# A change to a kernel

A Trainium2 kernel in raw Bass. Each change is traced through the code before it is run; then its result is given, and at the end why.

## The inputs

From the reference program:

~~~python
D_MODEL = 1024
BATCH = 1
SEQ = 256
DEPTH = 2
N_A_LAYERS = DEPTH // 2
N_B_LAYERS = DEPTH - N_A_LAYERS
N_DENSE = (DEPTH + 1) // 2
N_MOE = DEPTH // 2
RMS_EPS = 1e-6
A_HEADS = 4
A_INNER = D_MODEL
A_HEAD_DIM = A_INNER // A_HEADS
A_CONV = 4
A_CHUNK = 64
B_HEADS = 16
B_HEAD_DIM = D_MODEL // B_HEADS
B_KV_GROUPS = 4
B_REP = B_HEADS // B_KV_GROUPS
CMP_LEN = 32
CMP_STRIDE = 16
CMP_HIDDEN = 256
SEL_BLOCK = 64
SEL_TOPN = 16
WINDOW = 512
NSA_Q_BLOCK = 32
FORCED_SCORE = 1e4
FFN_DENSE = 2816
N_EXPERTS = 8
TOP_K = 2
FFN_EXPERT = 3584
FFN_TOKEN_BLOCK = 128
kernel_name = "yoco_mlstm_nsa_moe_block"
_drawn_inputs = setup_inputs
def setup_inputs(seed: int = 0) -> dict:
    key = jax.random.key(seed)
    ks = jax.random.split(key, 24)
    f32 = jnp.float32
    def nrm(k, shape, s):
        return jax.random.normal(k, shape, f32) * s
    D = D_MODEL
    HD = B_HEADS * B_HEAD_DIM
    GD = B_KV_GROUPS * B_HEAD_DIM
    i_bias = nrm(ks[4], (N_A_LAYERS, A_HEADS), 0.1)
    f_bias = jnp.linspace(3.0, 6.0, A_HEADS, dtype=f32)[None, :] + nrm(ks[5], (N_A_LAYERS, A_HEADS), 0.1)
    return {
        "x": nrm(ks[0], (BATCH, SEQ, D), 1.0),
        "norm_mix": 1.0 + nrm(ks[1], (DEPTH, D), 0.02),
        "norm_ffn": 1.0 + nrm(ks[2], (DEPTH, D), 0.02),
        "a_w_in": nrm(ks[3], (N_A_LAYERS, D, 4 * A_INNER + 2 * A_HEADS), D ** -0.5),
        "a_b_gate": jnp.concatenate([i_bias, f_bias], axis=-1),
        "a_conv": nrm(ks[6], (N_A_LAYERS, A_CONV, 2 * A_INNER), A_CONV ** -0.5),
        "a_norm_h": 1.0 + nrm(ks[7], (N_A_LAYERS, A_INNER), 0.02),
        "a_w_out": nrm(ks[8], (N_A_LAYERS, A_INNER, D), A_INNER ** -0.5),
        "norm_kv": 1.0 + nrm(ks[9], (D,), 0.02),
        "b_w_kv": nrm(ks[10], (D, 6 * GD), D ** -0.5),
        "b_cmp_pos": nrm(ks[11], (CMP_LEN, 2, B_HEAD_DIM), 0.02),
        "b_cmp_w1": nrm(ks[12], (2, CMP_LEN * B_HEAD_DIM, CMP_HIDDEN), (CMP_LEN * B_HEAD_DIM) ** -0.5),
        "b_cmp_w2": nrm(ks[13], (2, CMP_HIDDEN, B_HEAD_DIM), CMP_HIDDEN ** -0.5),
        "b_w_q": nrm(ks[14], (N_B_LAYERS, D, HD + 3 * B_HEADS), D ** -0.5),
        "b_b_gate": nrm(ks[15], (N_B_LAYERS, 3 * B_HEADS), 0.02),
        "b_w_out": nrm(ks[16], (N_B_LAYERS, HD, D), HD ** -0.5),
        "f_w_gu": nrm(ks[17], (N_DENSE, D, 2 * FFN_DENSE), D ** -0.5),
        "f_w_down": nrm(ks[18], (N_DENSE, FFN_DENSE, D), FFN_DENSE ** -0.5),
        "m_router": nrm(ks[19], (N_MOE, D, N_EXPERTS), D ** -0.5),
        "m_w_gu": nrm(ks[20], (N_MOE, N_EXPERTS, D, 2 * FFN_EXPERT), D ** -0.5),
        "m_w_down": nrm(ks[21], (N_MOE, N_EXPERTS, FFN_EXPERT, D), FFN_EXPERT ** -0.5),
        "norm_final": 1.0 + nrm(ks[22], (D,), 0.02),
    }
def setup_inputs(seed=0):
    import zlib
    import numpy as np
    out = dict(_drawn_inputs(seed))
    spreads = {}
    factors = {'norm_kv': 2.724, 'b_cmp_pos': 3.321, 'b_b_gate': 5.025, 'norm_final': 2.824}
    for name, (base, spread) in spreads.items():
        noise = np.random.default_rng([zlib.crc32(name.encode()), seed]).standard_normal(out[name].shape)
        drawn = base * np.exp(spread * noise) if base else spread * noise
        out[name] = __import__('jax').numpy.asarray(drawn.astype(out[name].dtype))
    for name, factor in factors.items():
        out[name] = (out[name] * factor).astype(out[name].dtype)
    return out
~~~

## The kernel

This version passes the check below. Parts that the changes do not touch are left out, as marked.

~~~python
import concourse.bass as bass
from concourse import mybir
from contextlib import ExitStack
P = 128
D, T = 1024, 256
NT, KD = T // P, D // P
HA, DA = 4, 256
HB, DB, G, R = 16, 64, 4, 4
NC_, CL, CS = 15, 32, 16
CH = 256
FD, NE, FE = 2816, 8, 3584
EPS = 1e-6
# ... lines 13 to 35 left out
C_END = C_WS + KD * WS
def trunk(nc, x, packed, wts, moe, norm_ffn1, norm_final, out):
# ... lines 38 to 51 left out
    w_hi, _ = sb("w_hi", [P, SPLIT, SLOT], FR)
    w_lo, _ = sb("w_lo", [P, RAW, SLOT], FR, raw_at)
    xs, _ = sb("xs", [P, NT, D])
    xn, xn_at = sb("xn", [P, NT, D])
    ht_hi, ht_at = sb("ht_hi", [P, KD, T], FR)
    ht_lo, _ = sb("ht_lo", [P, KD, T], FR)
    at_hi, a0 = sb("at_hi", [P, 22 * T], FR)
    at_lo, _ = sb("at_lo", [P, 22 * T], FR)
    arena_end = edge[0]
    sg, sg_at = sb("sg", [P, NT, 512])
    av, _ = sb("av", [P, NT, 512])
    pk, pk_at = sb("pk", [P, C_END])
    ws_hi, _ = sb("ws_hi", [P, KD, WS + NE], FR)
    ws_lo, _ = sb("ws_lo", [P, KD, WS], FR)
    ident, _ = sb("ident", [P, P])
    tri_mask, tri_at = sb("tri_mask", [P, T])
    small, small_at = sb("small", [P, 512])
    sel_oh, _ = sb("sel_oh", [P, NT, P], FR)
    slot_iota, _ = sb("slot_iota", [P, P])
    rows, _ = sb("rows", [4, 8, T], F32, sg_at)
    o = a0
    qk, _ = sb("qk", [P, 16, T], F32, o); o += 16 * T * 4
    va, _ = sb("va", [P, NT, HA, DA + 1], F32, o); o += NT * HA * (DA + 1) * 4
    og, _ = sb("og", [P, NT, D], F32, o); o += NT * D * 4
    wd, _ = sb("wd", [P, HA, 384], F32, o); o += HA * 384 * 4
    pd, _ = sb("pd", [P, 2, 384], F32, o); o += 2 * 384 * 4
    nsel, _ = sb("nsel", [4, HA, P], F32, o); o += HA * P * 4
    assert o <= arena_end
    o = a0
    kt, _ = sb("kt", [P, 2, G, T], F32, o); o += 2 * G * T * 4
    vv, _ = sb("vv", [P, NT, 2, G * DB], F32, o); o += NT * 2 * G * DB * 4
    qt, _ = sb("qt", [P, 8, T], F32, o); o += 8 * T * 4
    ct_at = o
    ct, _ = sb("ct", [P, 2, G, T], F32, o); o += 2 * G * T * 4
    xf_at = o
    xf, _ = sb("xf", [P, XW], F32, o); o += (XW * 4 + 31) // 32 * 32
    hidt, _ = sb("hidt", [P, 2, 2, G * NC_], F32, o); o += 4 * G * NC_ * 4
    vbd, _ = sb("vbd", [P, G, R * DB], F32, o); o += G * R * DB * 4
    dat, _ = sb("dat", [P, NT, T], F32, o); o += NT * T * 4
    att, _ = sb("att", [P, 2, 2, 32], F32, o); o += 128 * 4
    gat, _ = sb("gat", [P, NT, 48], F32, o); o += 96 * 4
    coef, _ = sb("coef", [P, 2, 32], F32, o); o += 64 * 4
    assert o <= arena_end, (o, arena_end)
    xc_hi, _ = sb("xc_hi", [P, XW], FR, ct_at)
    xc_lo, _ = sb("xc_lo", [P, XW], FR, sg_at)
    hid, _ = sb("hid", [G * NC_, 2, CH], F32, small_at)
    sc, _ = sb("sc", [P, SC, 512], F32, xf_at)
    ptg = [sb("pt_even", [P, 4, R, P], F32, sg_at)[0], sb("pt_odd", [P, 4, R, P], F32, ct_at)[0]]
    pc, _ = sb("pc", [P, HB, 32], F32, small_at)
    hg_hi, _ = sb("hg_hi", [P, NT, D], FR, a0 + 28 * P * 4)
    hg_lo, _ = sb("hg_lo", [P, NT, D], FR, a0 + 22 * T * 4 + 28 * P * 4)
    junk, _ = sb("junk", [P, NT, D], F32, a0)
    pct, _ = sb("pct", [P, NT, 512], F32, xn_at)
    rows_g, _ = sb("rows_g", [P, D], F32, xn_at)
    y_hi, _ = sb("y_hi", [P, D], FR, xn_at)
    y_lo, _ = sb("y_lo", [P, D], FR, xn_at + D * 4)
    g1b, _ = sb("g1b", [P, D], F32, sg_at)
    gfb, _ = sb("gfb", [P, D], F32, ht_at)
    dcb, dcb_at = sb("dcb", [P, NT, HB, NC_])
    cval, _ = sb("cval", [P, NT, NC_])
    ones, _ = sb("ones", [P, P])
    tri1, _ = sb("tri1", [P, P])
    tri8, _ = sb("tri8", [P, NE, NE])
    at_b, hk_at = sb("at_b", [P, 28 * P], FR)
    selt, _ = sb("selt", [P, 2, 2 * P], FR)
    gcol, _ = sb("gcol", [P, 2])
    hk_hi, _ = sb("hk_hi", [P, KD, T], FR, hk_at)
    hk_lo, _ = sb("hk_lo", [P, KD, T], FR, hk_at + KD * T * 4)
    assert KD * T * 8 <= (28 + 4) * P * 4
    iot, _ = sb("iot", [P, NE])
    tab, _ = sb("tab", [1, 32], I32)
    posj, _ = sb("posj", [P, NT, COLS])
    gatej, _ = sb("gatej", [P, NT, COLS])
    consts, _ = sb("consts", [P, 4])
    stats, _ = sb("stats", [P, 64])
    cmx, _ = sb("cmx", [P, 2, HB])
    kc, _ = sb("kc", [P, G, 48])
    big8, _ = sb("big8", [P, 2, NT * NE * NE], F32, dcb_at)
    lgt, _ = sb("lgt", [P, NT, P], F32, dcb_at)
    rt, _ = sb("rt", [P, 16, NT * NE])
    picks, _ = sb("picks", [P, 12, NE], F32, dcb_at)
    pwork, _ = sb("pwork", [P, NT, 8, NE], F32, dcb_at + 12 * NE * 4)
    sgt, _ = sb("sgt", [P, 2, 4 * CAP_B], F32, pk_at)
    avt, _ = sb("avt", [P, 2, 4 * CAP_B], F32, pk_at + 8 * CAP_B * 4)
    fold, _ = sb("fold", [P, CAP_B], F32, tri_at)
    assert edge[0] <= nc.sbuf_usable_end, edge[0]
    B = [ctx.enter_context(nc.psum_tensor(f"bank{i}", [P, 512], F32)) for i in range(8)]
# ... lines 139 to 149 left out
    s_sq, s_rstd, s_xn = sem("squares_summed"), sem("rstd_ready"), sem("xn_ready")
    s_xt, s_hth, s_htl = sem("transposed"), sem("ht_hi_ready"), sem("ht_lo_ready")
# ... lines 152 to 166 left out
    s_w2, s_kc = sem("compressed"), sem("compressed_copied")
# ... lines 168 to 187 left out
    FF0, DN0, KV0, W10, VV0, BO0, N0 = 20, 42, 53, 59, 65, 67, 71
# ... lines 189 to 218 left out
    def _(sp):
# ... lines 220 to 257 left out
        for n in range(4):
# ... lines 259 to 261 left out
            sp.dma_start(out[0, t * P:(t + 1) * P, w], xn[:, t, w]).then_inc(s_out, 16)
        sp.wait_ge(s_out, 16 * 4)
    @block.gpsimd
    def _(pool):
# ... lines 266 to 271 left out
        step(g.memset(ident[:], 0.0))
        step(g.affine_select(out=ident[:], in_=ident[:], compare_op=ALU.not_equal, fill=1.0, base=0,
# ... lines 274 to 348 left out
    def _(act):
        a = nc.scalar.activation
        done = [0]
        def split_to(m):
            while done[0] <= min(m, N0 - 1 + TURN):
                n = done[0]
                act.wait_ge(landed[n % RAW], 16 * (n // RAW + 1))
                if n >= SPLIT:
                    act.wait_ge(s_used, n - SPLIT + 1)
                a(w_hi[:, n % SPLIT, :], raw[:, n % RAW, :], ACT.Copy).then_inc(s_hi, 1)
                done[0] += 1
# ... lines 360 to 367 left out
        def square(i, t, updates=None, dst=xn):
# ... lines 369 to 373 left out
        def squares(i, updates=None, dst=xn):
            for t in range(NT):
                square(i, t, updates, dst)
        def tile_high(t, gain, base, banks, pairs=range(4)):
            for b in pairs:
                act.wait_ge(s_xt, base + 4 * t + b + 1)
# ... lines 380 to 383 left out
        def ht_high(p, gain, base, dst=ht_hi, banks=(0, 1, 2, 3)):
            for b in range(4):
                act.wait_ge(s_xt, base + b + 1)
# ... lines 387 to 392 left out
        split_to(0)
        act.wait_ge(s_pk, 16)
        ht_high(0, 0, 0)
        a(ws_hi[:, :, 0:WS], pk[:, C_WS:C_END].rearrange("p (k n) -> p k n", k=KD), ACT.Copy).then_inc(s_wshi, 1)
# ... lines 397 to 406 left out
        for s in range(8):
            split_to(s + AHEAD)
# ... lines 409 to 417 left out
        split_to(V0 + AHEAD)
# ... lines 419 to 423 left out
        for c in range(2):
            split_to(V0 + 2 * c + 1 + AHEAD)
# ... lines 426 to 433 left out
        def head_out(h):
            act.wait_ge(s_den, h + 1)
            for t in range(NT):
                a(xn[:, t, h * DA:(h + 1) * DA], num_banks(h)[t][:, 0:DA], ACT.Copy,
                  scale=stats[:, 52 + t:53 + t]).then_inc(s_hs, 1)
            for t in range(NT):
                act.wait_ge(s_hs, 2 * h + t + 1)
                col = 36 + 4 * (h // 2) + 2 * (h % 2) + t
                a(wd[:, h, 0:DA], xn[:, t, h * DA:(h + 1) * DA], ACT.Square,
                  accum_out=stats[:, col:col + 1]).then_inc(s_hq, 1)
                act.wait_ge(s_hq, 2 * h + t + 1)
        for h in range(HA):
            if h == 3:
                head_out(3)
            split_to(O0 + h + AHEAD)
# ... lines 449 to 452 left out
        split_to(WO0 + AHEAD - 1)
# ... lines 454 to 456 left out
        split_to(FF0 + 1)
# ... lines 458 to 460 left out
        split_to(FF0 + 2)
        tile_high(1, 2, 12, (4, 5, 6, 7), (2, 3))
        square(1, 1, 0)
        def act_high(bank, dst, n):
            act.wait_ge(s_tp, n)
            a(dst, bank, ACT.Copy).then_inc(s_tph, 1)
        def dense_high(c):
            for b in range(2 if c < 5 else 1):
                act_high(B[4 + b][:, :], at_hi[:, (4 * c + 2 * b) * T:(4 * c + 2 * b + 2) * T], 2 * c + b + 1)
        for c in range(6):
            n = FF0 + 4 * c
            width = 512 if c < 5 else 256
            split_to(n + (1 if c < 5 else 0) + AHEAD)
# ... lines 474 to 481 left out
            split_to(n + (3 if c < 5 else 1) + AHEAD)
        dense_high(5)
        split_to(KV0 - 1 + AHEAD)
# ... lines 485 to 487 left out
        for i in range(4):
            split_to(KV0 + i + AHEAD)
            act.wait_ge(s_used, KV0 + i + 1)
            bank = B[4 + i % 2]
            lower = bank[0:64, :].rearrange("p (b t) -> p b t", b=2)
# ... lines 493 to 502 left out
        def q_copied(i):
            split_to(Q_SLOT[i] + AHEAD)
# ... lines 505 to 509 left out
        for c in range(2):
            split_to(W10 + 2 * c + 1 + AHEAD)
# ... lines 512 to 522 left out
        for odd in range(2):
            rows_ = slice(64 * odd, 64 * odd + 64)
            a(kc[rows_, :, 32 * odd:32 * odd + NC_], B[5][rows_, 0:G * NC_].rearrange("p (g n) -> p g n", g=G),
              ACT.Copy).then_inc(s_kc, 1)
        for r in range(R):
            a(vbd[32 * r:32 * r + NC_, :, r * DB:(r + 1) * DB],
              B[6][0:NC_, 0:G * DB].rearrange("p (g d) -> p g d", g=G), ACT.Copy).then_inc(s_kc, 1)
        split_to(BO0 + 1)
# ... lines 531 to 561 left out
        for n in range(2 * HB):
# ... lines 563 to 577 left out
            if n in (24, 26):
                split_half(BO0 + 2, n == 26)
        head_t(2 * HB - 1)
        group_high(2 * G - 2)
        split_to(BO0 + 3)
        group_high(2 * G - 1)
        act.dma_start(g1b[:], norm_ffn1.partition_broadcast(P).rearrange("p a d -> p (a d)")).then_inc(s_g1b, 16)
        split_to(N0 + 1)
        def gained_high(t):
            act.wait_ge(s_hgx, t + 1)
            a(hg_hi[:, t, :], xn[:, t, :], ACT.Copy).then_inc(s_hgh, 1)
# ... lines 589 to 593 left out
        a(xn[:, 1, 0:512], xs[:, 1, 0:512], ACT.Square, accum_out=stats[:, 20:21]).then_inc(s_sqh, 1)
        act.wait_ge(s_xu, 12)
        a(xn[:, 1, 512:D], xs[:, 1, 512:D], ACT.Square, accum_out=stats[:, 13:14]).then_inc(s_sq, 1)
# ... lines 597 to 602 left out
        split_to(N0 + 2)
        gained_high(1)
        split_to(N0 - 1 + TURN)
        def gathered_rows(h, bank, n):
            act.wait_ge(s_ga, n + h + 1)
            a(rows_g[:, h * 512:(h + 1) * 512], bank[:, :], ACT.Copy).then_inc(s_gr, 1)
        def gathered_high(h, bank, n, kind):
            first, width = (0, P) if kind == 0 else (4, CAP_B)
            act.wait_ge(s_gt, n + h + 1)
            a(ht_hi[:, first + 2 * h:first + 2 * h + 2, :].rearrange("p k (o t) -> p (k o) t", o=2)[:, :, 0:width],
              bank[:, :].rearrange("p (k t) -> p k t", k=4)[:, :, 0:width], ACT.Copy).then_inc(s_gah, 1)
# ... lines 614 to 622 left out
        def phase(i, first, up, up_plus, down, gather, gather_job):
# ... lines 624 to 635 left out
            def high_a(c, plus):
                act.wait_ge(s_tp, (i + plus) * 7 + (11 + c + 1))
                a(at_hi[:, 4 * c * P:(4 * c + 4) * P], B[4 + c % 2][:, :], ACT.Copy).then_inc(s_tph, 1)
# ... lines 639 to 730 left out
    def _(dve):
        v = nc.vector
        done, ch = [0], [0]
        def split_to(m):
            while done[0] <= min(m, N0 - 1 + TURN):
                n = done[0]
                dve.wait_ge(s_hi, n + 1)
                v.tensor_tensor(w_lo[:, n % RAW, :], raw[:, n % RAW, :], w_hi[:, n % SPLIT, :].bitcast(F32),
                                ALU.subtract).then_inc(s_lo, 1)
                done[0] += 1
# ... lines 741 to 751 left out
        def normed_tile(i, t):
            dve.wait_ge(s_rstd, NT * i + t + 1)
            v.tensor_scalar(xn[:, t, :], xs[:, t, :], stats[:, 4 * i + 2 + t:4 * i + 3 + t], None,
                            ALU.mult).then_inc(s_xn, 1)
# ... lines 756 to 793 left out
        small_weights = pk[:, C_WS:C_END].rearrange("p (k n) -> p k n", k=KD)
# ... lines 795 to 810 left out
        for s in range(8):
            split_to(s + AHEAD)
# ... lines 813 to 831 left out
        split_to(V0 + AHEAD - 1)
# ... lines 833 to 837 left out
        split_to(O0 + AHEAD - 1)
# ... lines 839 to 856 left out
        for h in range(HA):
            if h + 1 < HA:
                weighted(h + 1)
            if h < 3:
                split_to(O0 + h + AHEAD)
            inv_den(h)
        for b in range(2):
            dve.wait_ge(s_hr, b + 1)
            for t in range(NT):
                dve.wait_ge(s_oc, 2 * b + t + 1)
                for h in (2 * b, 2 * b + 1):
                    xv = xn[:, t, h * DA:(h + 1) * DA]
# ... lines 869 to 871 left out
                    if h == 3:
                        dve.wait_ge(s_dc, ch[0])
                        ins.then_inc(s_xn, 1)
# ... lines 875 to 879 left out
        split_to(FF0 + 1)
        residual(0, (4, 5, 6, 7), FF0 - 1, range(2))
        tile_low(2, 0, 2, (0, 1, 2, 3))
        residual(0, (4, 5, 6, 7), FF0 - 1, (2,))
        tile_low(2, 1, 2, (4, 5, 6, 7), (0, 1))
        residual(0, (4, 5, 6, 7), FF0 - 1, (3,))
        split_to(FF0 + 2)
        tile_low(2, 1, 2, (4, 5, 6, 7), (2, 3))
        def dense_low(c):
            for b in range(2 if c < 5 else 1):
                dve.wait_ge(s_tph, 2 * c + b + 1)
                dst = slice((4 * c + 2 * b) * T, (4 * c + 2 * b + 2) * T)
                v.tensor_tensor(at_lo[:, dst], B[4 + b][:, :], at_hi[:, dst].bitcast(F32), ALU.subtract).then_inc(s_tpl, 1)
        for c in range(6):
            n = FF0 + 4 * c
            width = 512 if c < 5 else 256
            split_to(n + (1 if c < 5 else 0) + AHEAD)
            if c:
                dense_low(c - 1)
            split_to(n + (3 if c < 5 else 1) + AHEAD)
            for t in range(NT):
                tile_ready(dve, s_u, c, t, n + (3 if c < 5 else 1))
                dve.wait_ge(s_silu, 2 * c + t + 1)
                if c:
                    dve.wait_ge(s_tp, 2 * c)
                v.scalar_tensor_tensor(av[:, t, 0:width], B[2 + t][:, 0:width], stats[:, 6 + t:7 + t], sg[:, t, 0:width],
                                       ALU.mult, ALU.mult).then_inc(s_mul, 1)
        dense_low(5)
        split_to(KV0 - 2 + AHEAD)
        residual(1, (0, 1, 2, 3), KV0 - 1)
        normed(2)
        ht_low(3, 3, hk_hi, hk_lo)
        ht_low(4, 4)
        def token_blocks():
            for c in range(2):
                dve.wait_ge(s_kva, 2 * c + 2)
                dve.wait_ge(s_kvd, 2 * c + 2)
                dst = xf[:, 960 * c:960 * c + 960].rearrange("p (j n) -> p j n", j=16)
                for g in range(G):
                    src = ct[:, c, g, :]
                    blocks = bass.AP(src.tensor, src.offset, [list(src.ap[0]), [2, 16], [CS, NC_]])
                    pos = pk[:, C_POS + 16 * c:C_POS + 16 * c + 16].rearrange("p (j o) -> p j o", o=1).broadcast_to([P, 16, NC_])
                    ins = v.tensor_tensor(dst[:, :, g * NC_:(g + 1) * NC_], blocks, pos, ALU.add)
                    if g == G - 1:
                        dve.wait_ge(s_dc, ch[0])
                        ins.then_inc(s_xf, 1)
                    else:
                        ins.then_inc(s_dc, 1)
                        ch[0] += 1
        for i in range(4):
            split_to(KV0 + i + AHEAD)
            dve.wait_ge(s_used, KV0 + i + 1)
            upper = B[4 + i % 2][64:128, :].rearrange("p (b t) -> p b t", b=2)
            if i < 2:
                v.tensor_copy(ct[0:64, i, 1::2, :], upper).then_inc(s_kvd, 1)
                v.tensor_copy(ct[64:128, i, 1::2, 0:T - 1], upper[:, :, 1:T]).then_inc(s_kvd, 1)
            else:
                v.tensor_copy(kt[0:64, i - 2, 1::2, :], upper).then_inc(s_kvd, 1)
                v.tensor_copy(kt[64:128, i - 2, 1::2, :], upper).then_inc(s_kvd, 1)
            if i == 1:
                token_blocks()
        dve.wait_ge(s_xch, 1)
        v.tensor_tensor(xc_lo[:], xf[:], xc_hi[:].bitcast(F32), ALU.subtract).then_inc(s_xf, 1)
        split_to(Q_SLOT[2] + AHEAD)
        dve.wait_ge(s_ng, 1)
        for n, col in enumerate((8, 36)):
            v.tensor_tensor(gat[:, :, 24 * n:24 * n + 24],
                            B[2][:, T:T + 2 * WS].rearrange("p (t n) -> p t n", t=2)[:, :, col:col + 24],
                            pk[:, C_BG + 24 * n:C_BG + 24 * n + 24].rearrange("p (o n) -> p o n", o=1)
                            .broadcast_to([P, 2, 24]), ALU.add).then_inc(s_ngb, 1)
        dve.wait_ge(s_nge, 1)
# ... lines 951 to 957 stand in the diff
                dve.wait_ge(s_ct, t)
            p = pc[:, :, 0:NC_]
            step(v.tensor_tensor(p, B[7][:, :].rearrange("p (h n) -> p h n", n=32)[:, :, 0:NC_], dcb[:, cmp_tile(t), :, :], ALU.add))
            step(v.tensor_reduce(cmx[:, 0, :], p, AX.X, ALU.max))
            v.tensor_tensor(p, p, cmx[:, 0, :].rearrange("p (h o) -> p h o", o=1).broadcast_to([P, HB, NC_]),
                            ALU.subtract).then_inc(s_cb, 1)
        def cmp_sums(t):
            dve.wait_ge(s_ce, t + 1)
            p = pc[:, :, 0:NC_]
            step(v.tensor_tensor(p, p, cval[:, cmp_tile(t), :].rearrange("p (o n) -> p o n", o=1).broadcast_to([P, HB, NC_]),
                                 ALU.mult))
            step(v.tensor_reduce(cmx[:, 1, :], p, AX.X, ALU.add))
        def cmp_probs(t):
            p = pc[:, :, 0:NC_]
            step(v.tensor_scalar(cmx[:, 1, :], cmx[:, 1, :], 1e-30, None, ALU.max))
            step(v.reciprocal(cmx[:, 1, :], cmx[:, 1, :]))
            gv = gat[:, cmp_tile(t), :].rearrange("p (h b) -> p h b", b=3)
            step(v.tensor_tensor(cmx[:, 1, :], cmx[:, 1, :], gv[:, :, 0], ALU.mult))
            v.tensor_tensor(p, p, cmx[:, 1, :].rearrange("p (h o) -> p h o", o=1).broadcast_to([P, HB, NC_]),
                            ALU.mult).then_inc(s_cp, 1)
        def head_bias(n):
            t, h = head(n)
            lk = P * (t + 1)
            dve.wait_ge(s_as, n + 1)
            if n >= SC:
                dve.wait_ge(s_at, n - SC + 1)
            dst = sc[:, n % SC, 0:2 * lk].rearrange("p (b k) -> p b k", b=2)
            step(v.scalar_tensor_tensor(
                dst, dat[:, t, 0:lk].rearrange("p (o k) -> p o k", o=1).broadcast_to([P, 2, lk]),
                float(2.0 ** (-8.0 * (h + 1) / HB)), B[n % 3][:, 0:2 * lk].rearrange("p (b k) -> p b k", b=2),
                ALU.mult, ALU.add))
            v.tensor_reduce(att[:, 0, :, n:n + 1], dst, AX.X, ALU.max, negate=True).then_inc(s_ab, 1)
        def head_scale(n):
            t, h = head(n)
            lk = P * (t + 1)
            dve.wait_ge(s_ae, 2 * n + 2)
            step(v.reciprocal(coef[:, :, n:n + 1], att[:, 1, :, n:n + 1]))
            v.tensor_tensor(coef[:, :, n:n + 1], coef[:, :, n:n + 1],
                            gat[:, t, 3 * h + 1:3 * h + 3].rearrange("p (b o) -> p b o", o=1), ALU.mult).then_inc(s_cf, 1)
            dve.wait_ge(s_cf, n + 1)
            last = sc[:, n % SC, lk:2 * lk]
            v.tensor_scalar(last, last, coef[:, 1, n:n + 1], None, ALU.mult).then_inc(s_scd, 1)
        def group_low(grp):
            t, g = ORDER[grp]
            dve.wait_ge(s_aoh, 2 * grp + 2)
            for odd in range(2):
                dst = (slice(64 * odd, 64 * odd + 64), slice(2 * g, 2 * g + 2), slice(t * P, (t + 1) * P))
                v.tensor_tensor(ht_lo[dst], B[4 + grp % 2][0:64, :].rearrange("p (k o q) -> p o k q", k=2, o=2)[:, odd, :, :],
                                ht_hi[dst].bitcast(F32), ALU.subtract).then_inc(s_aol, 1)
# ... lines 1007 to 1012 stand in the diff
                head_bias(n + 2)
            if n in (1, 7):
                cmp_bias(n // 7)
            if n in (2, 9):
                cmp_sums(n // 9)
            if n in (2, 10):
                cmp_probs(n // 10)
            if n > 2 * R and n % R == 2:
                group_low(n // R - 2)
            if n in (25, 27):
                split_half(BO0 + 2, n == 27)
        group_low(2 * G - 2)
        split_to(BO0 + 3)
        group_low(2 * G - 1)
        split_to(N0 + 1)
        def gained_low(t):
            dve.wait_ge(s_hgh, t + 1)
            v.tensor_tensor(hg_lo[:, t, :], xn[:, t, :], hg_hi[:, t, :].bitcast(F32), ALU.subtract).then_inc(s_hgl, 1)
        def gained(t):
            dve.wait_ge(s_rstd, NT * 3 + t + 1)
            dve.wait_ge(s_g1b, 16)
            v.scalar_tensor_tensor(xn[:, t, :], xs[:, t, :], stats[:, 14 + t:15 + t], g1b[:], ALU.mult, ALU.mult).then_inc(s_hgx, 1)
        residual(2, (0, 1, 2, 7), N0 - 1, range(2))
        tile_low(5, 0, 6, (0, 3, 6, 1))
        residual(2, (0, 1, 2, 7), N0 - 1, (2,))
        gained(0)
        tile_low(5, 1, 6, (4, 5, 2, 7), (0, 1))
        residual(2, (0, 1, 2, 7), N0 - 1, (3,))
        gained_low(0)
        tile_low(5, 1, 6, (4, 5, 2, 7), (2, 3))
        def one_hot(j, cap=P):
            for t in range(NT):
                iota = slot_iota[:, 0:cap].rearrange("p (o n) -> p o n", o=1).broadcast_to([P, P // cap, cap])
                pos = posj[:, t, j].rearrange("p (o n) -> p o n", o=1).broadcast_to([P, P // cap, cap])
                v.tensor_tensor(sel_oh[:, t, :].rearrange("p (o n) -> p o n", n=cap), iota, pos,
                                ALU.is_equal).then_inc(s_sel, 1)
        r = [rt[:, k, :].rearrange("p (t e) -> p t e", t=NT) for k in range(16)]
        rf = [rt[:, k, :] for k in range(16)]
        L = r[0]
        dve.wait_ge(s_lg, 1)
        step(v.tensor_reduce(L, B[6][:, 0:2 * NT * NE].rearrange("p (t s e) -> p t e s", t=NT, s=2), AX.X, ALU.add))
        dve.wait_ge(s_rstd, NT * 3 + 2)
        step(v.tensor_tensor(L, L, stats[:, 14:16].rearrange("p (t o) -> p t o", o=1).broadcast_to([P, NT, NE]), ALU.mult))
        wins = big8[:, 0, :].rearrange("p (t e f) -> p t e f", t=NT, e=NE)
        ties = big8[:, 1, :].rearrange("p (t e f) -> p t e f", t=NT, e=NE)
        for t in range(NT):
            mine = L[:, t, :].rearrange("p (e o) -> p e o", o=1).broadcast_to([P, NE, NE])
            other = L[:, t, :].rearrange("p (o e) -> p o e", o=1).broadcast_to([P, NE, NE])
            v.tensor_tensor(wins[:, t, :, :], other, mine, ALU.is_gt).then_inc(s_dc, 1)
            v.tensor_tensor(ties[:, t, :, :], other, mine, ALU.is_equal).then_inc(s_dc, 1)
            ch[0] += 2
        step(v.tensor_reduce(r[4][:, :, 0], L, AX.X, ALU.max))
        v.tensor_tensor(r[1], L, r[4][:, :, 0:1].broadcast_to([P, NT, NE]), ALU.subtract).then_inc(s_le, 1)
        step(v.tensor_tensor(ties, ties, tri8[:].rearrange("p (o e) f -> p o e f", o=1).broadcast_to([P, NT, NE, NE]), ALU.mult))
        step(v.tensor_tensor(wins, wins, ties, ALU.add))
        step(v.tensor_reduce(r[3], wins, AX.X, ALU.add))
        v.tensor_scalar(rf[5], rf[3], 2.0, None, ALU.is_lt).then_inc(s_selm, 1)
        gained(1)
        dve.wait_ge(s_rank, 1)
        cnt = r[7][:, 0, :]
        step(v.tensor_copy(rt[:, 6:8, :].rearrange("p a b -> p (a b)"), B[1][:, 0:2 * NT * NE]))
        step(v.tensor_tensor(r[6][:, 1, :], r[6][:, 1, :], cnt, ALU.add))
        dve.wait_ge(s_selm, 1)
        step(v.scalar_tensor_tensor(rf[6], rf[6], 1.0, rf[5], ALU.add, ALU.mult))
        step(v.tensor_scalar(posj[:, :, 0:1], r[6][:, :, 0:1], -1.0, None, ALU.add))
        one_hot(slice(0, 1))
        gained_low(1)
        dve.wait_ge(s_lex, 1)
        step(v.tensor_tensor(rf[2], rf[2], rf[5], ALU.mult))
        step(v.tensor_reduce(r[4][:, :, 1], r[2], AX.X, ALU.add))
        step(v.reciprocal(r[4][:, :, 2], r[4][:, :, 1]))
# ... lines 1084 to 1160 left out
        def gathered_low(h, bank, n, kind):
            dve.wait_ge(s_gah, n + h + 1)
            if kind == 0:
                v.tensor_tensor(ht_lo[:, 2 * h:2 * h + 2, :].rearrange("p k t -> p (k t)"), bank[:, :],
                                ht_hi[:, 2 * h:2 * h + 2, :].rearrange("p k t -> p (k t)").bitcast(F32),
                                ALU.subtract).then_inc(s_gal, 1)
            else:
                both = ht_hi[:, 4 + 2 * h:6 + 2 * h, :].rearrange("p k (o t) -> p (k o) t", o=2)
                v.tensor_tensor(both[:, :, CAP_B:P], bank[:, :].rearrange("p (k t) -> p k t", k=4)[:, :, CAP_B:P],
# ... lines 1170 to 1174 left out
        split_to(N0 - 1 + TURN)
        def phase(i, first, up, up_plus, down, gather, gather_job):
# ... lines 1177 to 1186 left out
            def low_a(c, plus):
                dve.wait_ge(s_tph, (i + plus) * 7 + (11 + c + 1))
                dst = slice(4 * c * P, (4 * c + 4) * P)
                v.tensor_tensor(at_lo[:, dst], B[4 + c % 2][:, :], at_hi[:, dst].bitcast(F32), ALU.subtract).then_inc(s_tpl, 1)
# ... lines 1191 to 1261 left out
            if down is not None:
# ... lines 1263 to 1270 left out
                for n, bank in enumerate(scatter_banks(gather is None)):
# ... lines 1272 to 1275 left out
                    v.tensor_tensor(xv, xv, B[bank][:, :], ALU.add).then_inc(s_xu, 1)
# ... lines 1277 to 1293 left out
        for t in range(NT):
            inv = stats[:, 18 + t:19 + t]
            dve.wait_ge(s_rstd, 4 * NT + t + 1)
            for half in range(2):
                w = slice(half * 512, half * 512 + 512)
                v.scalar_tensor_tensor(xn[:, t, w], xs[:, t, w], inv, gfb[:, w], ALU.mult, ALU.mult).then_inc(s_fin, 1)
    @block.tensor
    def _(pe):
        mm = nc.tensor.matmul
        def mm3(out_, sh, sl, mh, ml, first, last):
            mm(out_, sh, mh, start=first, stop=False)
            mm(out_, sh, ml, start=False, stop=False)
            return mm(out_, sl, mh, start=False, stop=last)
        def wait_slot(n, i=None):
            pe.wait_ge(s_lo, (n if i is None else i * JOB_SLOTS + n) + 1)
        def transposed(p, xn_count, banks=(0, 1, 2, 3)):
            for t in range(NT):
                pe.wait_ge(s_xn, xn_count - NT + t + 1)
                for k in range(KD):
                    ins = nc.tensor.transpose(B[banks[k // 2]][:, (k % 2) * 256 + t * P:(k % 2) * 256 + (t + 1) * P],
                                              xn[:, t, k * P:(k + 1) * P], ident[:])
                    if t == NT - 1 and k % 2:
                        ins.then_inc(s_xt, 1)
        def turned_tile(t, xn_count, banks):
            pe.wait_ge(s_xn, xn_count)
            for k in range(KD):
                ins = nc.tensor.transpose(B[banks[k // 2]][:, (k % 2) * P:(k % 2 + 1) * P], xn[:, t, k * P:(k + 1) * P], ident[:])
                if k % 2:
                    ins.then_inc(s_xt, 1)
        def turned_x(t, stage, halves, banks):
            for h in halves:
                pe.wait_ge(s_xu, 4 * stage + 2 * t + h + 1)
                for k in range(4 * h, 4 * h + 4):
                    ins = nc.tensor.transpose(B[banks[k // 2]][:, (k % 2) * P:(k % 2 + 1) * P], xs[:, t, k * P:(k + 1) * P],
                                              ident[:])
                    if k % 2:
                        ins.then_inc(s_xt, 1)
# ... lines 1331 to 1339 left out
        def features(n, bank, fresh=None, hi=ht_hi, lo=ht_lo):
            wait_slot(n)
            for b in range(2):
                for k in range(KD):
                    if b == 0:
                        fresh_k(fresh, k)
                    ins = mm3(bank[:, b * 256:b * 256 + 256], weights(w_hi, n, 256)[:, k, b * P:(b + 1) * P],
                              weights(w_lo, n, 256)[:, k, b * P:(b + 1) * P], hi[:, k, :], lo[:, k, :],
                              k == 0, k == KD - 1)
# ... lines 1349 to 1393 left out
        def small_features(bank, fresh=None):
            for k in range(KD):
                fresh_k(fresh, k)
                ins = mm3(bank[0:WS, 0:T], ws_hi[:, k, 0:WS], ws_lo[:, k, :], ht_hi[:, k, :], ht_lo[:, k, :],
                          k == 0, k == KD - 1)
            return ins
        def small_tokens(bank, src):
            for t in range(NT):
                ins = nc.tensor.transpose(bank[:, T + t * WS:T + (t + 1) * WS], src[:, t * P:(t + 1) * P],
                                          ident[0:WS, 0:WS])
# ... lines 1404 to 1407 left out
        for k in range(KD):
            fresh_k(0, k)
            if k == KD // 2:
                wait_slot(QK0)
            for b in range(2):
                ins = mm3(B[6 + b][:, 0:T], weights(w_hi, QK0, 256)[:, k, b * P:(b + 1) * P],
                          weights(w_lo, QK0, 256)[:, k, b * P:(b + 1) * P], ht_hi[:, k, :], ht_lo[:, k, :], k == 0, k == KD - 1)
# ... lines 1415 to 1417 left out
        for s in range(1, 8):
# ... lines 1419 to 1421 left out
            if s == 4:
                pe.wait_ge(s_rows, 2)
                for row, c0 in ((4, 0), (7, 8)):
                    for t in range(NT):
                        ins = nc.tensor.transpose(B[5][:, c0 + 4 * t:c0 + 4 * t + 4],
                                                  rows[:, row, t * P:(t + 1) * P], ident[0:4, 0:4])
                ins.then_inc(s_cols, 1)
                for h in range(HA):
                    ins = mm(B[6 + h // 2][:, (h % 2) * T:(h % 2) * T + T], nsel[:, h, :], rows[:, 5, :],
# ... lines 1431 to 1436 left out
        def scores(h):
# ... lines 1438 to 1442 left out
            bank = B[4 + h % 2]
            for d in range(2):
                mm(bank[:, 0:T], qk[:, 8 + 2 * h + d, 0:P], qk[:, 2 * h + d, :], start=d == 0, stop=d == 1)
            for d in range(2):
                ins = mm(bank[:, T:384], qk[:, 8 + 2 * h + d, P:T], qk[:, 2 * h + d, P:T], start=d == 0, stop=d == 1)
            ins.then_inc(s_s, 1)
        def numerator(h):
# ... lines 1450 to 1457 left out
            mm(n0[:, 0:DA + 1], p[:, 0:P], va[:, 0, h, :], start=True, stop=True)
            mm(n1[:, 0:DA + 1], p[:, P:T], va[:, 0, h, :], start=True, stop=False)
            mm(n1[:, 0:DA + 1], p[:, T:384], va[:, 1, h, :], start=False, stop=True).then_inc(s_num, 1)
        scores(0)
        scores(1)
        pe.wait_ge(s_vc, 2)
        for h in range(HA):
            if h == 2:
                pe.wait_ge(s_vc, 4)
            c, half = divmod(h, 2)
            if h < 3:
                wide(O0 + h, 512, (2 - 2 * c, 3 - 2 * c), 4 * half, 4, half == 0, half == 1, s_o)
            numerator(h)
            if h + 2 < HA:
                scores(h + 2)
        wide(O0 + 3, 512, (0, 1), 4, 4, False, True, s_o)
        pe.wait_ge(s_oc, 3)
        turned_tile(0, 3, (2, 3, 6, 7))
        down_two(WO0, (4, 5, 6, 7), 0, True, False, {(0, 0, 1): lambda: turned_tile(1, 4, (0, 1, 2, 3))}, 1)
        down_two(WO0 + 2, (4, 5, 6, 7), 4, False, True,
                 {(1, 0, 0): lambda: turned_x(0, 0, (0, 1), (0, 1, 2, 3)), (1, 1, 0): lambda: turned_x(1, 0, (0,), (4, 5))}, 1)
        def first_gates():
            for t in range(NT):
                for half in range(2):
                    wait_slot(FF0 + half)
                    for k in range(4):
                        kt = 4 * half + k
                        fresh_tile(2, t, kt)
                        ins = mm3(B[t][:, :], hth(kt, t), htl(kt, t), weights(w_hi, FF0 + half, 512)[:, k, :],
                                  weights(w_lo, FF0 + half, 512)[:, k, :], kt == 0, kt == 7)
                    if t == 1:
                        ins.then_inc(s_used, 1)
                    elif half == 1:
                        ins.then_inc(s_g, 1)
                    else:
                        turned_x(1, 0, (1,), (4, 5, 6, 7))
        def dense_t(c):
            pe.wait_ge(s_mul, 2 * c + 2)
            for b in range(2 if c < 5 else 1):
                if c:
                    pe.wait_ge(s_tpl, 2 * (c - 1) + b + 1)
                for j in range(2):
                    for t in range(NT):
                        blk = 2 * b + j
                        ins = nc.tensor.transpose(B[4 + b][:, j * 256 + t * P:j * 256 + (t + 1) * P],
                                                  av[:, t, blk * P:(blk + 1) * P], ident[:])
                ins.then_inc(s_tp, 1)
        for c in range(6):
            n = FF0 + 4 * c
            if c:
                pe.wait_ge(s_silu, 2 * c)
            if c == 0:
                first_gates()
            elif c < 5:
                for half in range(2):
                    wide(n + half, 512, (0, 1), 4 * half, 4, half == 0, half == 1, s_g)
            else:
                wide(n, 256, (0, 1), 0, 8, True, True, s_g)
            if c:
                dense_t(c - 1)
                pe.wait_ge(s_mul, 2 * c)
            if c < 5:
                for half in range(2):
                    wide(n + 2 + half, 512, (2, 3), 4 * half, 4, half == 0, half == 1, s_u)
            else:
                wide(n + 1, 256, (2, 3), 0, 8, True, True, s_u)
        dense_t(5)
        def ath(k, t):
            return at_hi[:, k * T + t * P:k * T + (t + 1) * P]
        def atl(k, t):
            return at_lo[:, k * T + t * P:k * T + (t + 1) * P]
        pe.wait_ge(s_silu, 12)
# ... lines 1530 to 1536 stand in the diff
                pe.wait_ge(s_kvd, 2 * (i - 1))
            features(KV0 + i, B[4 + i % 2], None if i else 3, hk_hi, hk_lo)
        pe.wait_ge(s_htl, 40)
        for i in range(2):
            features(Q_SLOT[i], B[i])
        for c in range(2):
            if c == 0:
                pe.wait_ge(s_xf, 3)
            for half in range(2):
                n = W10 + 2 * c + half
                wait_slot(n)
                for j in range(8):
                    jj = 8 * half + j
                    at = 960 * c + 60 * jj
                    ins = mm3(B[6 + c][0:XM, 0:CH], xc_hi[:, at:at + XM], xc_lo[:, at:at + XM],
                              weights(w_hi, n, CH)[:, j, :], weights(w_lo, n, CH)[:, j, :], jj == 0, jj == 15)
                ins.then_inc(s_used, 1)
        small_features(B[2]).then_inc(s_sf, 1)
        pe.wait_ge(s_qc, 1)
        features(Q_SLOT[2], B[0])
        pe.wait_ge(s_sfc, 1)
        small_tokens(B[2], sc[0:WS, 2, 0:T]).then_inc(s_ng, 1)
        pe.wait_ge(s_hid, 2)
        pe.wait_ge(s_kva, 8)
        pe.wait_ge(s_kvd, 8)
        for c in range(2):
            for hb in range(2):
                ins = nc.tensor.transpose(B[4][:, (2 * c + hb) * 60:(2 * c + hb) * 60 + 60],
                                          hid[:, c, hb * P:(hb + 1) * P], ident[0:G * NC_, 0:G * NC_])
        ins.then_inc(s_hidt, 1)
        pe.wait_ge(s_qc, 2)
        features(Q_SLOT[3], B[1])
        pe.wait_ge(s_hidc, 1)
        w2 = pk[:, C_W2:C_W2 + 256].rearrange("p (c h d) -> p c h d", c=2, h=2)
        for top in (0, 64):
            for hb in range(2):
                mm(B[5][top:top + 64, 0:G * NC_], w2[:, 0, hb, :], hidt[:, 0, hb, :], start=hb == 0, stop=hb == 1)
        for g in range(G):
            for hb in range(2):
# ... lines 1576 to 1582 stand in the diff
            for k in range(KD):
                ins = mm3(B[4 + i][:, t * 256:(t + 1) * 256], hk_hi[:, k, t * P:(t + 1) * P], hk_lo[:, k, t * P:(t + 1) * P],
                          weights(w_hi, n, 256)[:, k, :], weights(w_lo, n, 256)[:, k, :], k == 0, k == KD - 1)
            if t == NT - 1:
                ins.then_inc(s_used, 1)
        def cmp_scores(t, pairs):
            for pair in pairs:
                ins = mm(B[7][:, pair * 64:pair * 64 + 48], qt[:, pair, cmp_tile(t) * P:(cmp_tile(t) + 1) * P],
                         kc[:, 2 * pair // R, :], start=True, stop=True)
            if pairs[-1] == HB // 2 - 1:
                ins.then_inc(s_cs, 1)
        def cmp_transpose(t):
            pe.wait_ge(s_cp, t + 1)
            for g in range(G):
                ins = nc.tensor.transpose(B[7][:, g * P:(g + 1) * P],
                                          pc[:, g * R:(g + 1) * R, :].rearrange("p h n -> p (h n)"), ident[:])
            ins.then_inc(s_ct, 1)
        def head_scores(n):
            t, h = head(n)
            lk = P * (t + 1)
            lo = 64 * (h % 2)
            if n >= 3:
                pe.wait_ge(s_ab, n - 2)
            mm(B[n % 3][:, 0:2 * lk], qt[lo:lo + 64, h // 2, t * P:(t + 1) * P], kt[lo:lo + 64, :, h // R, 0:lk],
               start=True, stop=True).then_inc(s_as, 1)
        def head_transpose(n):
            blocks = 2 * (head(n)[0] + 1)
            pe.wait_ge(s_sca, n + 1)
            pe.wait_ge(s_scd, n + 1)
            if n >= 2:
                pe.wait_ge(s_atc, n - 1)
            for b in range(blocks):
                ins = nc.tensor.transpose(B[(3, 6)[n % 2]][:, b * P:(b + 1) * P], sc[:, n % SC, b * P:(b + 1) * P], ident[:])
            ins.then_inc(s_at, 1)
        def group_part(grp, j):
            t, g = ORDER[grp]
            if j == 0:
                pe.wait_ge(s_atc, R * (grp + 1))
                pe.wait_ge(s_ctc, 1 if t == FIRST_T else 2)
                pe.wait_ge(s_kva, 12)
                if grp >= 2:
                    pe.wait_ge(s_aol, 2 * (grp - 1))
            bank = B[4 + grp % 2]
            if j < 2 * (t + 1):
                b, k = divmod(j, t + 1)
                mm(bank[0:64, :], vv[:, k, b, g * DB:(g + 1) * DB], ptg[grp % 2][:, j, :, :]
                   .rearrange("p r q -> p (r q)"), start=j == 0, stop=False)
            ins = mm(bank[0:64, j * P:(j + 1) * P], vbd[:, g, j * DB:(j + 1) * DB], pct[:, t, g * P:(g + 1) * P],
                     start=False, stop=j == R - 1)
            if j == R - 1:
                ins.then_inc(s_av, 1)
        pe.wait_ge(s_qc, 4)
# ... lines 1635 to 1640 stand in the diff
        for n in range(2 * HB):
            if n + 3 < 2 * HB:
                head_scores(n + 3)
            if n > R:
                group_part((n - 1) // R - 1, (n - 1) % R)
            if n == 5:
# ... lines 1647 to 1652 stand in the diff
            if n in (3, 11):
                cmp_transpose(n // 11)
        group_part(2 * G - 2, R - 1)
        def heads_ready(k):
            pe.wait_ge(s_aol, 2 * (1 + max(ORDER.index((t, k)) for t in range(NT))))
        for k in range(2):
            heads_ready(k)
            down(BO0 + k, (0, 1, 2, 7), 2 * k, k == 0, False)
            if k == 0:
                for j in range(R):
                    group_part(2 * G - 1, j)
        heads_ready(2)
        heads_ready(3)
        banks_x = (4, 5, 2, 7)
        down_two(BO0 + 2, (0, 1, 2, 7), 4, False, True,
                 {(1, 0, 0): lambda: turned_x(0, 2, (0, 1), (0, 3, 6, 1)), (1, 1, 0): lambda: turned_x(1, 2, (0,), banks_x)})
        def logits(t, ks):
            for k in ks:
                fresh_tile(5, t, k)
                to = B[3 * t][0:2 * NE, 0:P]
                mm(to, ws_hi[:, k, 64:64 + 2 * NE], hth(k, t), start=k == 0, stop=False)
                ins = mm(to, ws_hi[:, k, 64:64 + 2 * NE], htl(k, t), start=False, stop=k == KD - 1)
            if ks[-1] == KD - 1:
                ins.then_inc(s_lgt, 1)
        pe.wait_ge(s_wslo, 2)
        logits(0, range(0, 4))
        turned_x(1, 2, (1,), banks_x)
        logits(0, range(4, KD))
        logits(1, range(KD))
        for t in range(NT):
            pe.wait_ge(s_lgc, t + 1)
            ins = nc.tensor.transpose(B[6][:, 2 * NE * t:2 * NE * (t + 1)], lgt[0:2 * NE, t, :], ident[0:2 * NE, 0:2 * NE])
        ins.then_inc(s_lg, 1)
        pe.wait_ge(s_selm, 1)
        mm(B[1][:, 0:2 * NE], tri1[:], rt[:, 5, :], start=True, stop=True)
        mm(B[1][:, 2 * NE:4 * NE], ones[:], rt[:, 5, :], start=True, stop=True).then_inc(s_rank, 1)
        def gather(h, bank, job, first=False):
            pe.wait_ge(s_sel, job * 2 + 2)
            for t in range(NT):
                if first:
                    pe.wait_ge(s_hgh, t + 1)
                for part in (hg_hi, hg_lo):
                    if first and part is hg_lo:
                        pe.wait_ge(s_hgl, t + 1)
                    ins = mm(bank[:, :], sel_oh[:, t, :], part[:, t, h * 512:(h + 1) * 512],
                             start=t == 0 and part is hg_hi, stop=t == 1 and part is hg_lo)
            ins.then_inc(s_ga, 1)
        def places(job):
            for t in range(NT):
                mm(B[6][:, 2 * P:2 * P + 1], sel_oh[:, t, :].bitcast(F32), gatej[:, t, column(job)], start=t == 0, stop=t == 1)
            for t in range(NT):
                ins = nc.tensor.transpose(B[6][:, t * P:(t + 1) * P], sel_oh[:, t, :].bitcast(F32), ident[:])
            ins.then_inc(s_gs, 1)
        def gather_t(h, bank, job):
            pe.wait_ge(s_gr, job * 2 + (h + 1))
            for k in range(4):
                ins = nc.tensor.transpose(bank[:, k * P:(k + 1) * P], rows_g[:, (4 * h + k) * P:(4 * h + k + 1) * P], ident[:])
            ins.then_inc(s_gt, 1)
        def gu(i, n, s, bank, kind):
            pe.wait_ge(s_lo, i * (2 * JOB_SLOTS) + (n + 1))
            half = s % 2
            for k in range(4):
                kk = 4 * half + k
                block = slice((kk % 2) * P, (kk % 2) * P + P)
                if kind == 0:
                    ins = mm3(bank[:, :], ht_hi[:, kk // 2, block], ht_lo[:, kk // 2, block], weights(w_hi, n, 512)[:, k, :],
                              weights(w_lo, n, 512)[:, k, :], kk == 0, kk == 7)
                else:
                    both = ht_hi[:, 4 + kk // 2, block]
                    mm(bank[:, :], both, weights(w_hi, n, 512)[:, k, :], start=kk == 0, stop=False)
                    ins = mm(bank[:, :], both, weights(w_lo, n, 512)[:, k, :], start=False, stop=kk == 7)
            ins.then_inc(s_used, 1)
        def down_part(i, n, d, kind, to=2):
# ... lines 1726 to 1730 left out
            for half in range(2):
                for k in range(2):
# ... lines 1733 to 1735 left out
                    if kind == 0:
                        ins = mm3(B[to + half][:, :], at_hi[:, block], at_lo[:, block], weights(w_hi, n, 1024)[:, k, w],
                                  weights(w_lo, n, 1024)[:, k, w], first, last)
                    else:
                        mm(B[to + half][:, :], at_b[:, block], weights(w_hi, n, 1024)[:, k, w], start=first, stop=False)
                        ins = mm(B[to + half][:, :], at_b[:, block], weights(w_lo, n, 1024)[:, k, w], start=False, stop=last)
# ... lines 1742 to 1744 left out
        def last_down(i, n):
            pe.wait_ge(landed[n % RAW], i * (16 * 2 * JOB_SLOTS // RAW) + 16 * (n // RAW + 1))
            pe.wait_ge(s_bact, i * 7 + 7)
            for half in range(2):
                mm(B[half][0:CAP_B, :], avt[:, 0, 3 * CAP_B:4 * CAP_B], raw[:, n % RAW, 1024 + half * 512:1536 + half * 512],
# ... lines 1750 to 1753 left out
            for half in range(2):
                w = slice(half * 512, half * 512 + 512)
                mm(B[half][:, :], at_b[:, block], weights(w_hi, n, 1024)[:, 0, w], start=False, stop=False)
                ins = mm(B[half][:, :], at_b[:, block], weights(w_lo, n, 1024)[:, 0, w], start=False, stop=True)
# ... lines 1758 to 1771 left out
        def phase(i, first, up, up_plus, down, gather_at, gather_job, following):
            paired = up is not None and down is not None
            length = (UP_SLOTS if up is not None else 0) + (DOWN_SLOTS if down is not None else 0)
            def turned(c, plus):
# ... lines 1776 to 1780 left out
                for j in range(4):
                    ins = nc.tensor.transpose(B[4 + c % 2][:, j * P:(j + 1) * P], av[:, 0, j * P:(j + 1) * P], ident[:])
                ins.then_inc(s_tp, 1)
            def folded(c):
# ... lines 1785 to 1790 left out
                for half, src in enumerate((sg, av)):
                    for j in range(4):
                        to = (4 * half + j) * CAP_B
                        ins = mm(B[4 + c % 2][:, to:to + CAP_B], src[:, c % 2, j * P:(j + 1) * P], fold[:],
# ... lines 1795 to 1860 left out
            for n, b in enumerate(scatter_banks(gather_at is None)):
# ... lines 1862 to 1864 left out
                mm(B[b][:, :], sel, y_hi[:, half * 512:(half + 1) * 512], start=True, stop=False)
                mm(B[b][:, :], sel, y_lo[:, half * 512:(half + 1) * 512], start=False, stop=True).then_inc(s_scat, 1)
# ... lines 1867 to 1879 left out
def kernel(**inputs):
# ... lines 1881 to 1884 left out
    def columns(v):
        return v.reshape(KD, P).T
# ... lines 1887 to 1901 left out
    packed[:, C_WS:C_END] = ws.reshape(KD, P, WS).transpose(1, 0, 2).reshape(P, KD * WS)
# ... lines 1903 to 1943 left out
~~~

## The check

Each version is built for the chip and then run in the instruction-level simulator with its race detector on. The run must end, and the outputs must be finite and agree with the reference within bounds. A version can fail by a data race, a semaphore race, a deadlock, NaN or inf, wrong values, a read of memory that it has not written, or a refusal by the build. The simulator fills memory that was never written with NaN and refuses most reads of bytes that still belong to an earlier tile.

## Change 1, to the kernel above

~~~diff
--- before.py
+++ after.py
@@ -951,7 +951,6 @@
         g96 = gat[:].rearrange("p t n -> p (t n)")
         step(v.tensor_scalar(g96, g96, 1.0, None, ALU.add))
         step(v.reciprocal(g96, g96))
-        split_to(BO0 + 1)
         def cmp_bias(t):
             dve.wait_ge(s_cs, t + 1)
             if t:
@@ -1007,6 +1006,7 @@
         dve.wait_ge(s_const, 4)
         head_bias(0)
         head_bias(1)
+        split_to(BO0 + 1)
         for n in range(2 * HB):
             head_scale(n)
             if n + 2 < 2 * HB:
@@ -1530,7 +1530,18 @@
         for k in range(11):
             pe.wait_ge(s_tpl, min(k + 1, 11))
             down(DN0 + k, (0, 1, 2, 3), 2 * k, k == 0, k == 10, ath, atl)
-        transposed(3, 6)
+        def held(bank, left, right, count):
+            for _ in range(count):
+                mm(bank[:, :], left, right, start=True, stop=True)
+        for t in range(NT):
+            held(B[6], at_hi[:, 0:P], at_hi[:, 0:512], 5)
+            pe.wait_ge(s_xn, 4 + t + 1)
+            for k in range(KD):
+                ins = nc.tensor.transpose(B[k // 2][:, (k % 2) * 256 + t * P:(k % 2) * 256 + (t + 1) * P],
+                                          xn[:, t, k * P:(k + 1) * P], ident[:])
+                if t == NT - 1 and k % 2:
+                    ins.then_inc(s_xt, 1)
+        held(B[6], at_hi[:, 0:P], at_hi[:, 0:512], 4)
         for i in range(4):
             if i >= 2:
                 pe.wait_ge(s_kva, 2 * (i - 1))
@@ -1576,7 +1587,6 @@
                 ins = mm(B[6][0:NC_, g * DB:(g + 1) * DB], hidt[:, 1, hb, g * NC_:(g + 1) * NC_], w2[:, 1, hb, :],
                          start=hb == 0, stop=hb == 1)
         ins.then_inc(s_w2, 1)
-        pe.wait_ge(s_kc, 6)
         def values(i, t):
             n = VV0 + i
             wait_slot(n)
@@ -1635,6 +1645,7 @@
         pe.wait_ge(s_ngb, 2)
         for n in range(3):
             head_scores(n)
+        pe.wait_ge(s_kc, 2)
         cmp_scores(0, range(HB // 2))
         for t in range(NT):
             values(0, t)
@@ -1647,6 +1658,8 @@
                 pe.wait_ge(s_ctc, 1)
             if n in (5, 6):
                 cmp_scores(1, range(4 * (n - 5), 4 * (n - 5) + 4))
+            if n == 1:
+                pe.wait_ge(s_kc, 6)
             head_transpose(n)
             if n < 2:
                 values(1, n)
~~~

### Trace

1. The diff, hunk by hunk.
 - Hunk 1 (DVE): `split_to(BO0 + 1)` leaves the place after `step(v.reciprocal(g96, g96))`. Touches `w_lo`, `s_hi`, `s_lo`.
 - Hunk 2 (DVE): the same call returns after `head_bias(1)`, before the head loop. Touches `s_as`, `sc` slots 0 and 1, B[0], B[1].
 - Hunk 3 (PE): `transposed(3, 6)` is written out in line, with `held(...)` matmuls (5, 5, 4) into B[6], whose operands come from `at_hi[:, 0:512]`. Touches `s_xn`, `s_xt`.
 - Hunk 4 (PE): `pe.wait_ge(s_kc, 6)` is removed after `s_w2`.
 - Hunk 5 (PE): `pe.wait_ge(s_kc, 2)` is added before `cmp_scores(0, ...)`.
 - Hunk 6 (PE): `pe.wait_ge(s_kc, 6)` is added at n == 1, before `head_transpose(1)`.

2. Moved split: can PE starve for a slot? Slots: KV0 = 53 gives 53..56, W10 = 59 gives 59..62, VV0 = 65 gives 65 and 66, BO0 = 67. The four Q slots fill the gaps 57, 58, 63, 64. Before the moved call DVE has run `split_to(Q_SLOT[2] + AHEAD)`, that is 63 + AHEAD. The value of `AHEAD` is left out, but `split_to(KV0 - 2 + AHEAD)` comes directly before `residual(1, (0, 1, 2, 3), KV0 - 1)`, which consumes the down projection whose last slot is 52. That slot must be split by 51 + AHEAD, so AHEAD is at least 1. Slot 64 is therefore split before the moved call, and `features(Q_SLOT[3], B[1])` gets its `s_lo` of 65.

3. Does a cycle arise through `values(0, t)`, which needs `s_lo` 66? Were AHEAD only 1, DVE would now reach slot 65 only after `head_bias(0)` and `head_bias(1)`. These wait `s_as` 1 and 2, and `s_at` only when n >= SC; `sc[0:WS, 2, 0:T]` shows SC of at least 3. PE issues `head_scores(0..2)` before `values(0, t)`, and the scores for n < 3 wait on no `s_ab`. So `s_as` reaches 3 without `s_lo` 66, DVE passes to the split, and `s_lo` rises one slot at a time. No cycle there.

4. Could ACT's own `split_to(BO0 + 1)` stall on DVE? It waits `landed` and `s_used`. `w_lo` is allocated at `raw_at`, so a raw slot is naturally released by use; the SP waits are left out. ACT's place is unchanged, and the `s_kc` increments come before it. If a slot needs the use of slot 65, that use comes from `values(0, 1)`, which needs only `s_kc` 2 and `s_lo` 66. DVE can supply the latter before slot 68 is needed. The order drains.

5. Does `head_bias(0)` now run too early? Formerly `s_as` implied `s_kc` 6, and DVE had also seen ACT's split. Now DVE may read B[0], B[1] and write `sc` slots 0 and 1 while ACT still copies B[6] to `vbd`. The slots cover the first 4096 bytes at `xf_at`. `xf` has XW floats, at least 1860 + 60 = 1920, or 7680 bytes, so slots 0 and 1 stay inside `xf`, clear of `hidt` and `vbd`. ACT's `xc_hi` copy of `xf` is covered by DVE's `s_xch` wait, and DVE's own read came earlier with PE's `s_xf` 3 wait behind `s_as`. `head_bias(2)`, for slot 2, comes after the moved split; `s_hi` 69 there puts ACT beyond all its `vbd` copies. PE's read of slot 2 precedes the scores. The ordering holds.

6. `held`: legality and contents. Stationary `at_hi[:, 0:P]` and moving `at_hi[:, 0:512]` are both FR in SBUF, 512 columns, and the output is one fp32 bank of 2 KiB. Each call starts and stops its own group. Columns 0:512 are k blocks 0 and 1, written by `dense_high(0)` before the downs that read them. No NaN source appears.

7. Is B[6] busy? Its last users were the transposes `turned_x(1, 0, (1,), (4, 5, 6, 7))`, read by `tile_high` and `tile_low`; the gate and up matmuls depend on those results, and the six dense trips plus eleven downs lie between. The dense transposes use B[4] and B[5]. Afterwards B[6] is written by the W1 matmuls with `jj == 0` as start, on the same engine. The Trainium skill, on TensorE, states that matmuls start and complete in program order. Nobody reads the held results, and no other engine touches that bank during the calls.

8. Is `at_hi[:, 0:512]` overwritten while held? Those are bytes a0..a0+2047, aliased by `kt`, `qk` and `junk`. `kt` begins at a0; its writers at i = 2 and 3 wait `s_used` of KV0 + i + 1 (the DVE one printed), incremented by features issued after the last held call. `qk` is dead by then. `junk` is a square destination on ACT. The stage 2 square sits in lines 485 to 487, left out; the default is `dst=xn`, and `xn` is free there because `normed(2)` rewrites it. In the last stage `y_hi` and `y_lo` occupy `xn`, which gives `junk` a purpose. The printed lines show no write of a0 in the window; a `junk` square there would be a race, but no line shows one.

9. In-line transposes. `transposed(3, 6)` waited 6 - 2 + t + 1 = 5, 6; the new wait is 4 + t + 1 = 5, 6. Banks k // 2 = 0..3, columns `(k % 2) * 256 + t * P`, increments of `s_xt` at t = 1 and k odd: four, as before. `residual` on DVE waits for the downs, not for the held calls, so `s_xn` still arrives.

10. `s_kc` counts. ACT issues two increments for `kc` from B[5], then four for `vbd` from B[6]; the Trainium skill's PSUM page gives ScalarE's queue as strict FIFO, so 2 means both `kc` halves. Readers: `cmp_scores(0, ...)` reads all of `kc`, after the wait of 2. `values(1, 0)` at n = 0 rewrites B[5], also after it. `values(0, t)` writes B[4], whose `hidt` data ACT released by `s_hidc`. `head_transpose(0)` uses B[3]. `head_transpose(1)` uses B[6] and follows the new wait of 6. `vbd` is first read by `group_part(0, 0)` at n = 5, later still. B[7] held W1 results, released by `s_hid` 2. `head_scores(0..2)` use B[0], B[1], B[2], released by `s_qc` 4 and `s_ngb` 2, with `kt` covered by `s_kva` 8 and `s_kvd` 8. Each former dependency of the removed wait has a new holder.

11. Weighing. No certain fault was found. The riskiest new access is `head_transpose(1)` into B[6] against ACT's `vbd` reads, closed by `pe.wait_ge(s_kc, 6)` at n == 1. The remaining doubt is the hidden destination of the stage 2 square against the held reads of a0. The forecast is a pass; a data race would be the next candidate.

Verdict before the run: it passes the check (chance of passing: 85 in 100).

### Result

The version passed the check.

## Why change 1 passed

A near version deadlocked:

~~~text
DeadlockException: Deadlock detected!
simulate(): machine quiescent with 63 timeline(s) still parked — deadlock:
  core 0 I-10318: parked on SemWait { wait: SyncWait { sync_type: semaphore, id: 127, ant_name: Some("xn_ready"), wait_mode: sem_ge_imm, wait_value: Some(7), wait_reg: None }, receive_overhead_ns: 29 }
  core 0 I-10336
~~~

From that version to this one:

~~~diff
--- before.py
+++ after.py
@@ -1536,5 +1536,5 @@
         for t in range(NT):
             held(B[6], at_hi[:, 0:P], at_hi[:, 0:512], 5)
-            pe.wait_ge(s_xn, 6 + t + 1)
+            pe.wait_ge(s_xn, 4 + t + 1)
             for k in range(KD):
                 ins = nc.tensor.transpose(B[k // 2][:, (k % 2) * 256 + t * P:(k % 2) * 256 + (t + 1) * P],
~~~

The easiest place to break was the written-out `transposed(3, 6)`. The helper waited `xn_count - NT + t + 1`, which is 5 and 6; the in-line copy must keep that arithmetic, and `pe.wait_ge(s_xn, 4 + t + 1)` gives 5 and 6.

The printed counts agree. The mLSTM stage ends at 4, because `turned_tile(0, 3, ...)` and `turned_tile(1, 4, ...)` wait 3 and 4. `normed(2)` then supplies two more, through `normed_tile`, for a total of 6 (the body of `normed` is left out).

The near version waited `6 + t + 1`, so 7 at t = 0. The message shows I-10318 parked on `xn_ready` with wait value 7. No increment past 6 comes at all: nothing after `normed(2)` raises `s_xn`. PE waits for a count that no increment reaches; the message does not name the cause.

The held matmuls touch only B[6], which nothing reads in the window and whose next writer is on the same queue. The removed `s_kc` wait is replaced by 2 before `cmp_scores(0, ...)` and 6 before `head_transpose(1)`.

The rule, from the code: a wait value must be one that increments not depending on that wait can reach.

The trace in hindsight. The forecast was right. Step 9 decided it: it recomputed the waits as 5 and 6 and matched them with the helper's, the very count that the near version broke. Steps 3 and 10 closed the moved split and the `s_kc` counts. 

Step 2's Q slots and `AHEAD`, step 8's square destination and step 10's releases through `s_qc` and `s_hid` leaned on left-out lines. The pass settles for the simulator that no race on `at_hi[:, 0:512]` arises and that slots arrive in time; it settles nothing about the chip.

To carry over. To carry over: when a helper with a semaphore count is written out in line, recompute the wait for every trip and check that its producer reaches that value without needing increments that depend on that wait.
